# A change to a kernel

A Trainium2 kernel in raw Bass for eight cores. Each change is traced through the code before it is run; then its result is given, and at the end why.

## The inputs

From the reference program:

~~~python
D_MODEL = 1024
BATCH = 2
SEQ = 8192
DEPTH = 2
N_MIXERS = 2
N_ATTN_LAYERS = (DEPTH + 1) // 2
N_GMLP_LAYERS = DEPTH // 2
HEAD_DIM = 64
N_Q_HEADS = D_MODEL // HEAD_DIM
N_KV_HEADS = 4
GQA_GROUP = N_Q_HEADS // N_KV_HEADS
WINDOW = 128
ROPE_THETA = 10000.0
Q_WIDTH = N_Q_HEADS * HEAD_DIM
KV_WIDTH = N_KV_HEADS * HEAD_DIM
QKV_WIDTH = Q_WIDTH + 2 * KV_WIDTH
CHUNK = 128
GMLP_WIDTH = 2 * D_MODEL
N_SGU_GROUPS = 8
SGU_GROUP_DIM = GMLP_WIDTH // N_SGU_GROUPS
N_EXPERT_GROUPS = 4
EXPERTS_PER_GROUP = 8
TOP_K_INNER = 2
EXPERT_FF = D_MODEL // 4
N_MOD = 6
DEEPNORM_ALPHA = (2.0 * DEPTH) ** 0.25
DEEPNORM_BETA = (8.0 * DEPTH) ** -0.25
LN_EPS = 1e-5
kernel_name = "hybrid_swa_sink_gmlp_hmoe_deepnorm_adaln"
def setup_inputs(seed: int = 0) -> dict:
    key = jax.random.key(seed)
    ks = list(jax.random.split(key, 32))
    D = D_MODEL
    def nrm(i, shape, scale):
        return jax.random.normal(ks[i], shape, jnp.float32) * scale
    x = nrm(0, (BATCH, SEQ, D), 1.0)
    c = nrm(1, (BATCH, D), 1.0)
    positions = (jnp.arange(SEQ, dtype=jnp.int32)[None, :]
                 + jax.random.randint(ks[2], (BATCH, 1), 0, 4096, dtype=jnp.int32))
    ada_w = nrm(3, (DEPTH, D, N_MOD * D), 0.2 * D ** -0.5)
    ada_b = nrm(4, (DEPTH, N_MOD * D), 0.02)
    post_ln_g = 1.0 + nrm(5, (DEPTH, 2, D), 0.1)
    post_ln_b = nrm(6, (DEPTH, 2, D), 0.02)
    attn_w_qkv = nrm(7, (N_ATTN_LAYERS, D, QKV_WIDTH), D ** -0.5)
    attn_b_qkv = nrm(8, (N_ATTN_LAYERS, QKV_WIDTH), 0.02)
    attn_sinks = nrm(9, (N_ATTN_LAYERS, N_Q_HEADS), 1.0)
    attn_w_o = nrm(10, (N_ATTN_LAYERS, Q_WIDTH, D), Q_WIDTH ** -0.5 * DEEPNORM_BETA)
    attn_b_o = nrm(11, (N_ATTN_LAYERS, D), 0.02)
    gmlp_w_in = nrm(12, (N_GMLP_LAYERS, D, 2 * GMLP_WIDTH), D ** -0.5)
    gmlp_b_in = nrm(13, (N_GMLP_LAYERS, 2 * GMLP_WIDTH), 0.02)
    gmlp_sgu_ln_g = 1.0 + nrm(14, (N_GMLP_LAYERS, GMLP_WIDTH), 0.1)
    gmlp_sgu_ln_b = nrm(15, (N_GMLP_LAYERS, GMLP_WIDTH), 0.02)
    gmlp_w_s = nrm(16, (N_GMLP_LAYERS, N_SGU_GROUPS, CHUNK, CHUNK), CHUNK ** -0.5)
    gmlp_b_s = 1.0 + nrm(17, (N_GMLP_LAYERS, N_SGU_GROUPS, CHUNK), 0.1)
    gmlp_w_out = nrm(18, (N_GMLP_LAYERS, GMLP_WIDTH, D), GMLP_WIDTH ** -0.5 * DEEPNORM_BETA)
    gmlp_b_out = nrm(19, (N_GMLP_LAYERS, D), 0.02)
    moe_w_group_router = nrm(20, (DEPTH, D, N_EXPERT_GROUPS), D ** -0.5)
    moe_b_group_router = nrm(21, (DEPTH, N_EXPERT_GROUPS), 0.01)
    moe_w_expert_router = nrm(22, (DEPTH, D, N_EXPERT_GROUPS * EXPERTS_PER_GROUP), D ** -0.5)
    moe_b_expert_router = nrm(23, (DEPTH, N_EXPERT_GROUPS * EXPERTS_PER_GROUP), 0.01)
    moe_w_gate_up = nrm(24, (DEPTH, N_EXPERT_GROUPS, EXPERTS_PER_GROUP, D, 2 * EXPERT_FF), D ** -0.5)
    moe_w_down = nrm(25, (DEPTH, N_EXPERT_GROUPS, EXPERTS_PER_GROUP, EXPERT_FF, D),
                     EXPERT_FF ** -0.5 * DEEPNORM_BETA)
    return {"x": x, "c": c, "positions": positions, "ada_w": ada_w, "ada_b": ada_b,
            "post_ln_g": post_ln_g, "post_ln_b": post_ln_b,
            "attn_w_qkv": attn_w_qkv, "attn_b_qkv": attn_b_qkv, "attn_sinks": attn_sinks,
            "attn_w_o": attn_w_o, "attn_b_o": attn_b_o,
            "gmlp_w_in": gmlp_w_in, "gmlp_b_in": gmlp_b_in, "gmlp_sgu_ln_g": gmlp_sgu_ln_g,
            "gmlp_sgu_ln_b": gmlp_sgu_ln_b, "gmlp_w_s": gmlp_w_s, "gmlp_b_s": gmlp_b_s,
            "gmlp_w_out": gmlp_w_out, "gmlp_b_out": gmlp_b_out,
            "moe_w_group_router": moe_w_group_router, "moe_b_group_router": moe_b_group_router,
            "moe_w_expert_router": moe_w_expert_router, "moe_b_expert_router": moe_b_expert_router,
            "moe_w_gate_up": moe_w_gate_up, "moe_w_down": moe_w_down}
~~~

## The kernel

This version passes the check below. Parts that the changes do not touch are left out, as marked.

~~~python
import math
import numpy as np
from contextlib import ExitStack
import concourse.bass as bass
import concourse.mybir as mybir
from concourse.bass_utils import run_bass_kernel_spmd
F32 = mybir.dt.float32
BF16 = mybir.dt.bfloat16
I32 = mybir.dt.int32
AF = mybir.ActivationFunctionType
ALU = mybir.AluOpType
AX = mybir.AxisListType
NT = 16
D = 1024
# ... lines 15 to 20 left out
class Buf:
    __slots__ = ("name", "w", "r", "pw", "pr")
    every = []
    def __init__(self, name):
        Buf.every.append(self)
        self.name = name
        self.w = []
        self.r = {}
        self.pw = []
        self.pr = {}
class Sched:
# ... lines 32 to 71 left out
    def op(self, eng, fn, reads=(), writes=(), joins=(), proc=None):
        proc = proc or eng
        if self.sfx:
            base, proc = proc, proc + self.sfx
            if proc not in self.cnt:
                self._proc(proc, self.isdma[base], base)
        deps = {}
        def dep(p, v):
            if self.base[p] != "pe" or eng != "pe":
                self._add_dep(deps, p, v)
        for b in reads:
            for p, v in b.w:
                dep(p, v)
        for b in writes:
            for p, v in b.w:
                dep(p, v)
            for (p, _), v in b.r.items():
                dep(p, v)
        for b in joins:
            for p, v in b.pw:
                dep(p, v)
            for (p, _), v in list(b.pr.items()) + list(b.r.items()):
                dep(p, v)
        self.cnt[proc] += 1
        c = self.cnt[proc]
        if self.isdma[proc] and c > self.NSLOT:
            self._add_dep(deps, proc, c - self.NSLOT)
        waits = self._mk_waits(eng, deps)
        self.ops.append((eng, fn, waits, proc, c))
        for b in reads:
            b.r[(proc, (c - 1) % self.NSLOT if self.isdma[proc] else 0)] = c
        for b in writes:
            b.pw, b.pr = b.w, b.r
            b.w = [(proc, c)]
            b.r = {}
        for b in joins:
            if not self.isdma[proc]:
                b.w = [q for q in b.w if q[0] != proc]
            b.w.append((proc, c))
        return c
# ... lines 112 to 167 left out
    def emit(self):
# ... lines 169 to 178 left out
        for eng, fn, waits, proc, c in self.ops:
# ... lines 180 to 190 left out
            if fn is None:
                continue
            ins = fn(e)
            if self.isdma[proc]:
                ins.then_inc(sems[(proc, (c - 1) % self.NSLOT)], 16)
            elif c in self.needed[proc]:
                ins.then_inc(sems[proc], c - last_inc[proc])
                last_inc[proc] = c
def build(stop_after=None):
    nc = bass.Bass("TRN2", target_bir_lowering=False)
    def din(name, shape, dt=F32):
        return nc.dram_tensor(name, list(shape), dt, kind="ExternalInput").ap()
    xin = din("xin", [17 * 128, D])
    pos_d = din("pos", [128, 17], I32)
    cT_d = din("cT", [128, 8])
    ident_d = din("ident", [128, 128])
# ... lines 207 to 209 left out
    lng_d = din("post_ln_g", [4, D])
    lnb_d = din("post_ln_b", [4, D])
    lngT_d = din("post_ln_gT", [4, 128, 8])
    lnbT_d = din("post_ln_bT", [4, 128, 8])
    wqkv_d = din("attn_w_qkv", [D, 1536])
    bqkv_d = din("attn_b_qkv", [1, 1536])
    sinks_d = din("attn_sinks", [1, 16])
    wo_d = din("attn_w_o", [D, D])
# ... lines 218 to 224 left out
    bout_d = din("gmlp_b_out", [1, D])
    tokid_d = din("tokid", [128, NT], I32)
    rmask_d = din("rmask", [128, 8])
    wr_d = din("moe_wr", [2, D, 36])
    br_d = din("moe_br", [2, 1, 36])
    wmoe_d = din("moe_w", [2, 32, 128, 6144])
    rconst_d = din("rconst", [128, 76])
    ut_d = din("ut", [128, 128])
# ... lines 233 to 239 stand in the diff
    ys_d = nc.dram_tensor("ys", [8192, D], F32, kind="Internal").ap()
    out_d = nc.dram_tensor("out", [NT * 128, D], F32, kind="ExternalOutput").ap()
    es = ExitStack()
    with es:
        S = Sched(nc, es)
        for p in ("dx", "dw", "dc", "do", "dg", "ds"):
            S.dma_proc(p)
# ... lines 247 to 251 left out
        banks = [es.enter_context(nc.psum_tensor(f"bank{i}", [128, 512], F32)) for i in range(8)]
        bankbf = [b[:].bitcast(BF16) for b in banks]
        PB = [Buf(f"bank{i}") for i in range(8)]
        bank_rr = [0]
        bank_pool = [list(range(8))]
        def next_bank():
            bank_rr[0] += 1
            return bank_pool[0][bank_rr[0] % len(bank_pool[0])]
        x = sb("x", [128, NT, D])
        BX = [Buf(f"x{t}") for t in range(NT)]
        hTf = sb("hT", [128, NT * D], BF16)
# ... lines 263 to 266 left out
        A1 = sb("A1", [128, D]); A0 = sb("A0", [128, D])
        BA1, BA0 = Buf("A1"), Buf("A0")
        gtbm = sb("gtbm", [128, D]); gtbf = sb("gtbf", [128, D])
        Bgtbm, Bgtbf = Buf("gtbm"), Buf("gtbf")
        ident = sb("ident", [128, 128], BF16); Bident = Buf("ident")
        onesrow = sb("onesrow", [128, 128], BF16); Bonesrow = Buf("onesrow")
        cact_rep = sb("cact_rep", [128, 8, 128], BF16); Bcact = Buf("cact")
        ctmp = sb("ctmp", [128, 8]); Bctmp = Buf("ctmp")
        xnbf = sb("xnb", [128, 2 * D], BF16)
        xnb = [xnbf[:, i * D:(i + 1) * D] for i in range(2)]
        Bxnb = [Buf(f"xnb{i}") for i in range(2)]
        st_ = [sb(f"st{i}", [128, 2, 6]) for i in range(2)]
        mvt = sb("mvt", [128, NT, 2]); rstdt = sb("rstdt", [128, NT]); nmr_ = [sb(f"nmr{i}", [128, 1]) for i in range(2)]
# ... lines 280 to 286 stand in the diff
        eps_t = sb("eps_t", [128, 1]); Beps = Buf("eps")
        H1 = [sb(f"H1_{i}", [128, 8]) for i in range(4)]
        H0 = [sb(f"H0_{i}", [128, 8]) for i in range(4)]
        BHa = [Buf(f"Haff{i}") for i in range(4)]
        fmg = sb("fmg", [128, 8]); fmb = sb("fmb", [128, 8])
        Bfmg, Bfmb = Buf("fmg"), Buf("fmb")
        wr = [sb(f"wr{l}", [128, 8, 36], BF16) for l in range(2)]
        brr = [sb(f"brr{l}", [128, 36], BF16) for l in range(2)]
# ... lines 295 to 308 left out
        gid = [g for g, (t0, n) in enumerate(GROUPS) for _ in range(n)]
# ... lines 310 to 336 left out
        hTr = [xnb[i].rearrange("p (k c) -> p k c", k=8) for i in range(2)]
        Bout = Buf("out")
        def dma(eng, proc, out, in_, reads=(), writes=()):
            S.op(eng, lambda e: e.dma_start(out=out, in_=in_), reads=reads, writes=writes, proc=proc)
        def takes_over(dst, src):
            for d in dst:
                for s in src:
# ... lines 344 to 346 left out
        def bc_load(dst, bdst, row_ap, reads=()):
            n = row_ap.shape[-1]
            dma("sp", "dc", dst[:, 0:n], row_ap.to_broadcast([128, n]), reads=reads, writes=[bdst])
        MS = {}
        dma("pool", "dw", ident[:], ident_d, writes=[Bident])
# ... lines 352 to 357 left out
        dma("sp", "dc", ctmp[:], cT_d, writes=[Bctmp])
        dma("sp", "dc", rconst[:], rconst_d, writes=[Brconst])
        S.op("dve", lambda e: e.memset(onesm[:], 1.0), writes=[Bonesm])
        S.op("act", lambda e: e.activation(out=ctmp[:], in_=ctmp[:], func=AF.Silu), reads=[Bctmp], writes=[Bctmp])
        S.op("dve", lambda e: e.tensor_copy(out=cact_rep[:], in_=ctmp[:].unsqueeze(2).to_broadcast([128, 8, 128])),
             reads=[Bctmp], writes=[Bcact])
        def haff_combine(idx, ln_idx, sc, sh, bsrc):
            rd = bsrc
            if ln_idx is None:
                S.op("dve", lambda e: e.tensor_copy(out=H1[idx][:], in_=sc), reads=rd, writes=[BHa[idx]])
                S.op("dve", lambda e: e.tensor_copy(out=H0[idx][:], in_=sh), reads=rd, writes=[BHa[idx]])
            else:
                dma("sp", "dc", fmg[:], lngT_d[ln_idx], writes=[Bfmg])
                dma("sp", "dc", fmb[:], lnbT_d[ln_idx], writes=[Bfmb])
# ... lines 372 to 377 left out
        def make_aset(ln_idx, bias_row, gtb, bgtb, scale=ALPHA):
            bc_load(A1, BA1, lng_d[ln_idx:ln_idx + 1, :])
            bc_load(A0, BA0, lnb_d[ln_idx:ln_idx + 1, :])
            if scale != 1.0:
                S.op("dve", lambda e: e.tensor_scalar(out=A1[:], in0=A1[:], scalar1=scale, scalar2=None, op0=ALU.mult),
                     reads=[BA1], writes=[BA1])
            if bias_row is None:
                if scale != 1.0:
                    S.op("dve", lambda e: e.tensor_scalar(out=A0[:], in0=A0[:], scalar1=scale, scalar2=None, op0=ALU.mult),
                         reads=[BA0], writes=[BA0])
            else:
                vt, bvt = MS["vecT"], MS["BvecT"]
                bc_load(vt, bvt, bias_row)
                S.op("dve", lambda e: e.tensor_tensor(out=vt[:], in0=vt[:], in1=gtb[:], op=ALU.mult),
                     reads=[bvt, bgtb], writes=[bvt])
                S.op("dve", lambda e: e.scalar_tensor_tensor(out=A0[:], in0=A0[:], scalar=scale, in1=vt[:],
                                                             op0=ALU.mult, op1=ALU.add),
                     reads=[BA0, bvt], writes=[BA0])
        def router_logits(l, t, hr, bhr):
            bk = next_bank()
# ... lines 398 to 405 left out
        def vop(fn, reads=(), writes=()):
            S.op("dve", fn, reads=list(reads) + [Brs], writes=list(writes) + [Brs])
        def argmax_onehot(src, m, oh, n, riota, ot):
            g_ = src.shape[1]
            vop(lambda e: e.tensor_reduce(out=m, in_=src, axis=AX.X, op=ALU.max))
            vop(lambda e: e.tensor_tensor(out=oh, in0=src, in1=m.unsqueeze(2).to_broadcast([128, g_, n]),
                                          op=ALU.is_equal))
            vop(lambda e: e.tensor_tensor(out=oh, in0=oh, in1=riota.unsqueeze(1).to_broadcast([128, g_, n]),
                                          op=ALU.mult), reads=[Brconst])
            vop(lambda e: e.tensor_reduce(out=ot, in_=oh, axis=AX.X, op=ALU.max))
            vop(lambda e: e.tensor_tensor(out=oh, in0=oh, in1=ot.unsqueeze(2).to_broadcast([128, g_, n]),
# ... lines 417 to 422 left out
        def route_a(g):
# ... lines 424 to 435 left out
            S.op("dve", lambda e: e.tensor_tensor(out=gex, in0=gex, in1=glm.unsqueeze(2).to_broadcast([128, n, 4]),
                                                  op=ALU.subtract), reads=[Brs, bg], writes=[bg])
            vop(lambda e: e.tensor_tensor(
                out=s4.rearrange("p t (g e) -> p t g e", g=4), in0=lg[:, ts, 4:36].rearrange("p t (g e) -> p t g e", g=4),
                in1=go.unsqueeze(3).to_broadcast([128, n, 4, 8]), op=ALU.mult), reads=[Blg[g]])
# ... lines 441 to 445 left out
            for k, o in ((0, o1), (1, o2)):
                S.op("dve", (lambda k=k, o=o: lambda e: e.tensor_tensor(
                    out=oh12[:, k, ts, :].rearrange("p t (g e) -> p t g e", g=4),
                    in0=go.unsqueeze(3).to_broadcast([128, n, 4, 8]),
# ... lines 450 to 484 left out
        def route_c(g, l):
# ... lines 486 to 495 left out
            vop(lambda e: e.tensor_tensor(out=rt, in0=oh12[:, :, ts, :],
                                          in1=ps.unsqueeze(1).to_broadcast([128, 2, n, 32]), op=ALU.mult), reads=[Boh12])
            vop(lambda e: e.tensor_reduce(out=rk_, in_=rt, axis=AX.X, op=ALU.add))
            vop(lambda e: e.tensor_tensor(
                out=rt, in0=oh12[:, :, ts, :],
                in1=rconst[:, 12:44].unsqueeze(1).unsqueeze(1).to_broadcast([128, 2, n, 32]),
# ... lines 502 to 510 left out
            vop(lambda e: e.tensor_tensor(out=hi_, in0=hi_, in1=tr, op=ALU.subtract), reads=[Brconst])
# ... lines 512 to 521 left out
        def route_d(g):
            t0, n = GROUPS[g]
            for t in range(t0, t0 + n):
                for k in range(2):
                    c = k * NT + t
                    S.op("pool", (lambda t=t, c=c: lambda e: e.indirect_dma_start(
                        out=tab_d, out_offset=bass.IndirectOffsetOnAxis(ap=idx[:, c:c + 1], axis=0),
                        in_=tokid[:, t:t + 1], in_offset=None))(),
                         reads=[Btokid, Bidx[g]], writes=[Bsc[c]], proc="dg")
        def route_step(t, l):
            for d, fns in ((2, (route_d, route_w)), (1, (route_e, route_b, route_c)), (0, (route_a,))):
                u = t - d
                if 0 <= u < NT and (u == NT - 1 or gid[u + 1] != gid[u]):
                    for fn in fns:
                        if fn is route_c:
# ... lines 537 to 548 left out
        def rsqrt(dst, bdst, var, bvar):
            S.op("pool", lambda e: e.tensor_tensor(out=dst, in0=var, in1=eps_t[:], op=ALU.add),
                 reads=[bvar, Beps], writes=[bdst])
            S.op("pool", lambda e: e.tensor_tensor(out=dst, in0=dst, in1=mhalf[:], op=ALU.pow),
                 reads=[bdst, Beps], writes=[bdst])
        def ln_xhat(t, dst, bdst):
# ... lines 555 to 560 left out
            S.op("act", lambda e: e.activation(out=dst, in_=xa, func=AF.Identity, scale=rstdt[:, t:t + 1], bias=nmr[:]),
                 reads=[bxa, Brstd_[t], Bnmr], writes=[bdst])
        def affine(t):
            xa, bxa = xv[t]
            S.op("dve", lambda e: e.scalar_tensor_tensor(out=xa, in0=xa, scalar=mvt[:, t, 0:1], in1=A1[:],
                                                         op0=ALU.subtract, op1=ALU.mult),
                 reads=[bxa, Bmv_[t], BA1], writes=[bxa])
            S.op("dve", lambda e: e.scalar_tensor_tensor(out=xa, in0=xa, scalar=rstdt[:, t:t + 1], in1=A0[:],
                                                         op0=ALU.mult, op1=ALU.add),
                 reads=[bxa, Brstd_[t], BA0], writes=[bxa])
        def store_xh(t, src, bsrc):
            dma("sp", "ds", xh_d[t * 128:(t + 1) * 128, :], src, reads=[bsrc], writes=[Bxh[t]])
        def finalize_b(t, i, haff, hdst=None, bhdst=None, parked=False, on_act=4, src=None):
            bks = [next_bank(), next_bank()]
            sv, bsv = src if src is not None else (None, None) if i is None else (xnb[i], Bxnb[i])
            for k in range(8):
                if parked:
                    S.op("pe", (lambda k=k: lambda e: e.matmul(
                        banks[bks[k // 4]][:, (k % 4) * 128:(k % 4 + 1) * 128], hT[:, t, k, :], ident[:],
                        start=True, stop=True))(),
                         reads=[BH[t], Bident], writes=[PB[bks[k // 4]]])
                    continue
                S.op("pe", (lambda k=k: lambda e: e.matmul(
                    banks[bks[k // 4]][:, (k % 4) * 128:(k % 4 + 1) * 128], sv[:, k * 128:(k + 1) * 128], ident[:],
                    start=True, stop=True))(),
                     reads=[bsv, Bident], writes=[PB[bks[k // 4]]])
            hd = hT[:, t, :, :] if hdst is None else hdst
            bhd = BH[t] if bhdst is None else bhdst
            for k in range(8):
                src = banks[bks[k // 4]][:, (k % 4) * 128:(k % 4 + 1) * 128]
                w = dict(writes=[bhd]) if k == 0 else dict(joins=[bhd])
                if k < on_act:
                    S.op("act", (lambda k=k, src=src: lambda e: e.activation(
                        out=hd[:, k, :], in_=src, func=AF.Identity,
                        scale=H1[haff][:, k:k + 1], bias=H0[haff][:, k:k + 1]))(),
                         reads=[PB[bks[k // 4]], BHa[haff]], **w)
                else:
                    S.op("dve", (lambda k=k, src=src: lambda e: e.tensor_scalar(
                        out=hd[:, k, :], in0=src, scalar1=H1[haff][:, k:k + 1], scalar2=H0[haff][:, k:k + 1],
                        op0=ALU.mult, op1=ALU.add))(),
                         reads=[PB[bks[1]], BHa[haff]], **w)
        def dump_and_end():
            for t in range(NT):
                dma("sp", "do", out_d[t * 128:(t + 1) * 128, :], x[:, t, :], reads=[BX[t]], writes=[Bout])
            S.wait_all("sp", [Bout])
# ... lines 606 to 620 left out
        def moe_conv(l):
            ex = next(conv[l], None)
            if ex is not None:
                dma("pool", "dw", wb_d[l, ex], wmoe_d[l, ex], writes=[Bwb[l][ex]])
        def moe_load(l, ex):
            v, b = wslot(l, ex)
            if ex in CAST[l]:
                dma("sp", "ds", v, wb_d[l, ex], reads=[Bwb[l][ex]], writes=[b])
            else:
                dma("pool", "dw", v, wmoe_d[l, ex], writes=[b])
        def ov_load(l, ex):
            dma("pool", "dw", W[:, (ex % 4) * 6144:(ex % 4 + 1) * 6144], wmoe_d[l, ex], writes=[BW[ex % 4]])
        def moe_fold(ex):
            _, wdn = moe_views(ex % 4)
            S.op("pool", lambda e: e.tensor_tensor(out=wdn, in0=wdn, in1=gtbf[:].unsqueeze(1).to_broadcast([128, 2, D]),
                                                   op=ALU.mult), reads=[BW[ex % 4], Bgtbf], writes=[BW[ex % 4]])
        stg1 = [a[:].bitcast(BF16).rearrange("p (k n) -> p k n", k=8) for a in (A1, A0)]
        Bstg1 = [BA1, BA0]
        def ada_issue(l, j, nb, buf, bbuf):
            dma("pool", "dw", buf.rearrange("p k n -> p (k n)"), adaP_d[l, j, nb], writes=[bbuf])
        def ada_consume(l, j, nb, buf, bbuf, bias, bbias, then):
            bk = next_bank()
# ... lines 643 to 647 left out
                         reads=[Bcact, bbuf], writes=[PB[bk]])
            c = j * 8 + nb * 2
            S.op("dve", lambda e: e.scalar_tensor_tensor(
                out=adfm[:, c:c + 2], in0=banks[bk][:, 0:2], scalar=(0.0 if j in (0, 3) else 1.0),
                in1=bias[:, c:c + 2], op0=ALU.add, op1=ALU.add), reads=[PB[bk], bbias], writes=[Badfm[j]])
            if nb < 3:
                return
            if j in (0, 3):
# ... lines 656 to 662 stand in the diff
                    allow_slow_non_contiguous=True),
                     reads=[Badfm[j]], writes=[Bmod[r]], proc="dc")
            if then is not None:
                then()
        def mods_rest(bias0, bbias0):
            chunks = [(l, j, nb) for l, j in ((0, 5), (1, 1), (1, 0), (1, 4), (1, 3), (1, 2), (1, 5)) for nb in range(4)]
            def issue(n):
                l, j, nb = chunks[n]
# ... lines 671 to 673 left out
            for n in range(len(chunks)):
                l, j, nb = chunks[n]
                b, bb = (bias0, bbias0) if l == 0 else (adabT, BadabT)
# ... lines 677 to 682 left out
        with esA:
# ... lines 684 to 694 left out
            boT = sb("boT", [128, 8]); BboT = Buf("boT")
            bhi = sb("bhi", [128, 8]); bhi16 = sb("bhi16", [128, 8], BF16); Bbhi = Buf("bhi")
# ... lines 697 to 712 left out
            borow, Bborow = gtf16[:, 1024:2048], Buf("borow")
# ... lines 714 to 724 left out
            gtrow, Bgtrow = A1[:], BA1
# ... lines 726 to 733 left out
            def early_consume(n, then=None):
                ada_consume(0, *early[n], *spot[n], adab0, Badab0, then)
            def x_load(t):
                if t >= 6:
                    takes_over([BX[t]], [Bch_x[t - 6]])
                dma("sp", "dx", x[:, t, :], xin[(t + 1) * 128:(t + 2) * 128, :], writes=[BX[t]])
            S.op("dve", lambda e: e.memset(bqkv[:], 0.0), writes=[Bbqkv])
            S.op("dve", lambda e: e.memset(kpad[:], 0.0), writes=[Bkpad])
            for i in range(3):
                S.op("dve", (lambda i=i: lambda e: e.memset(Vaug[i][:], 1.0))(), writes=[BV[i]])
            dma("sp", "dc", posi, pos_d, writes=[Bpos])
            dma("sp", "dc", invf, invf_d, writes=[Binvf])
# ... lines 746 to 752 stand in the diff
            dma("sp", "dc", adabT[:], adabT_d[1], writes=[BadabT])
            S.op("dve", lambda e: e.memset(slots[:], 0), writes=[Bslots])
            dma("sp", "dc", tab_d.rearrange("(p n) o -> p (n o)", p=128), slots[:], reads=[Bslots], writes=Bsc)
            x_load(0); x_load(1)
            dma("pool", "dw", bqkv[0:1, :], bqkv_d, writes=[Bbqkv])
            for n in range(8):
                early_issue(n)
            for h in range(2):
                dma("pool", "dw", Wqkv[:, 4 * h:4 * h + 4, :],
                    wqkv_d[h * 512:(h + 1) * 512, :].rearrange("(k p) n -> p k n", p=128), writes=[BWqkv[h]])
            for t in range(2, 6):
                S.op("sp", (lambda t=t: lambda e: e.dma_start(out=x[:, t, :], in_=xin[(t + 1) * 128:(t + 2) * 128, :]))(),
                     reads=[BWqkv[0]], writes=[BX[t]], proc="dx")
            dma("pool", "dw", maskb[:], masks_d.rearrange("m p n -> p m n"), writes=[Bmask])
            for n in range(8, 12):
                early_issue(n)
            for h in range(2):
                dma("pool", "dw", Wo[:, 4 * h:4 * h + 4, :],
# ... lines 771 to 773 left out
            dma("pool", "dw", utm[:], ut_d, writes=[Butm])
            for l in range(2):
                dma("pool", "dw", brr[l][0:1, :], br_d[l], writes=[Bwr[l]])
                dma("pool", "dw", wr[l][:], wr_d[l].rearrange("(k p) n -> p k n", p=128), writes=[Bwr[l]])
            S.op("dve", lambda e: e.tensor_copy(out=posf, in_=posi), reads=[Bpos], writes=[Bpos])
            S.op("dve", lambda e: e.tensor_tensor(out=ang, in0=posf.unsqueeze(2).to_broadcast([128, 17, 32]),
                                                  in1=invf.unsqueeze(1).to_broadcast([128, 17, 32]), op=ALU.mult),
                 reads=[Bpos, Binvf], writes=[Bang])
            def sin_of(dst, bdst, shift):
                if shift != 0.0:
                    S.op("dve", lambda e: e.tensor_scalar(out=dst[:], in0=ang, scalar1=shift, scalar2=None, op0=ALU.add),
                         reads=[Bang], writes=[bdst])
                    a_src, ba = dst[:], bdst
# ... lines 787 to 791 left out
                S.op("dve", lambda e: e.scalar_tensor_tensor(out=dst[:], in0=kf, scalar=-C1, in1=a_src,
                                                             op0=ALU.mult, op1=ALU.add), reads=[Bkf, ba], writes=[bdst])
                S.op("dve", lambda e: e.scalar_tensor_tensor(out=dst[:], in0=kf, scalar=-C2, in1=dst[:],
                                                             op0=ALU.mult, op1=ALU.add), reads=[Bkf, bdst], writes=[bdst])
                S.op("dve", lambda e: e.tensor_scalar(out=dst[:], in0=dst[:], scalar1=3.1415925, scalar2=-3.1415925,
                                                      op0=ALU.min, op1=ALU.max), reads=[bdst], writes=[bdst])
                S.op("act", lambda e: e.activation(out=dst[:], in_=dst[:], func=AF.Sin), reads=[bdst], writes=[bdst])
# ... lines 799 to 803 left out
            with ExitStack():
                def pro_copy(t):
                    if t < NT:
                        src, bsrc = (xh, Bqk32) if t < 0 else (x[:, t, :], BX[t])
                        S.op("act", lambda e: e.activation(out=xb, in_=src, func=AF.Copy), reads=[bsrc], writes=[Bxb])
                def pro(t):
                    if t < 0:
                        finalize_b(t, None, 0, hdst=hTh, bhdst=BhTh, src=(xb, Bxb))
                    elif t < NT:
                        finalize_b(t, None, 0, src=(xb, Bxb))
                def X1(t):
# ... lines 815 to 830 left out
                    for nb, bk in qb:
                        if nb < 2:
                            S.op("act", (lambda nb=nb, bk=bk: lambda e: e.activation(
                                out=qk32[:, nb * 8:(nb + 1) * 8, :], in_=banks[bk][:].rearrange("p (h d) -> p h d", d=64),
                                func=AF.Copy))(), reads=[PB[bk]], writes=[Bqk32])
                        else:
                            S.op("act", (lambda bk=bk: lambda e: e.activation(
                                out=qk32[:, 16:20, :], in_=banks[bk][:, 0:256].rearrange("p (h d) -> p h d", d=64),
                                func=AF.Copy))(), reads=[PB[bk]], writes=[Bqk32])
                            S.op("act", (lambda bk=bk: lambda e: e.activation(
                                out=vcur[:, :, 0:64], in_=banks[bk][:, 256:512].rearrange("p (h d) -> p h d", d=64),
                                func=AF.Copy))(), reads=[PB[bk]], writes=[bvcur])
                def rope(t):
# ... lines 844 to 848 left out
                    cb = cosT[:, tt, :].unsqueeze(1).to_broadcast([128, nh, 32])
                    sbc = sinT[:, tt, :].unsqueeze(1).to_broadcast([128, nh, 32])
# ... lines 851 to 854 left out
                    if not halo:
                        S.op("dve", lambda e: e.tensor_tensor(out=rot[:, 0:16, 0:32], in0=tA[:, 0:16, :], in1=tB[:, 0:16, :],
                                                              op=ALU.subtract), reads=[BtA, BtB], writes=[Brot])
                    for half in range(2):
                        S.op("dve", (lambda half=half: lambda e: e.tensor_tensor(
                            out=kpad[:, :, half, half * 64:half * 64 + 32], in0=tA[:, 16:20, :], in1=tB[:, 16:20, :],
                            op=ALU.subtract))(), reads=[BtA, BtB], writes=[Bkpad])
# ... lines 862 to 872 left out
                def X2k(t):
                    cur = (t + 1) % 2
                    tb = [next_bank(), next_bank()]
                    for v in range(8):
                        S.op("pe", (lambda v=v: lambda e: e.matmul(
                            banks[tb[v // 4]][:, (v % 4) * 128:(v % 4 + 1) * 128], kpad[:, v // 2, v % 2, :], ident[:],
                            start=True, stop=True))(),
                             reads=[Bkpad, Bident], writes=[PB[tb[v // 4]]])
                    for hb in range(2):
                        S.op("act", (lambda hb=hb: lambda e: e.activation(
                            out=kT[cur][:, hb * 4:(hb + 1) * 4, :], in_=banks[tb[hb]][:].rearrange("p (v c) -> p v c", v=4),
                            func=AF.Copy))(), reads=[PB[tb[hb]]], writes=[BkT[cur]])
                def X2q(t):
                    tb = [next_bank(), next_bank()]
                    for j in range(8):
                        S.op("pe", (lambda j=j: lambda e: e.matmul(
                            banks[tb[j // 4]][:, (j % 4) * 128:(j % 4 + 1) * 128], rot2[:, j * 128:(j + 1) * 128], ident[:],
                            start=True, stop=True))(),
                             reads=[Brot, Bident], writes=[PB[tb[j // 4]]])
# ... lines 892 to 895 left out
                def Y1(t, between):
# ... lines 897 to 904 left out
                    def scores(g):
                        pi = g % 2
                        for blk, (ktile, bkt, mi) in enumerate([(kT[prv], BkT[prv], 2 if first_tile else 1),
# ... lines 908 to 910 left out
                            S.op("pe", (lambda bk=bk, mi=mi: lambda e: e.matmul(
                                banks[bk][:].rearrange("p (a c) -> p a c", a=4), ident[:],
                                maskb[:, mi, :].unsqueeze(1).to_broadcast([128, 4, 128]), start=True, stop=False))(),
                                 reads=[Bident, Bmask], writes=[PB[bk]])
# ... lines 915 to 923 left out
                    def pv(g):
                        pi = g % 2
                        for i in range(4):
# ... lines 927 to 929 left out
                            for blk, (vt, bvt) in enumerate([(vprv, bvprv), (vcur, bvcur)]):
# ... lines 931 to 934 left out
                    def norm(b3):
# ... lines 936 to 943 left out
                        S.op("dve", lambda e: e.tensor_tensor(
                            out=ao[:, hs:hs + n, :], in0=ov[:, :, 0:64],
                            in1=dent[:, hs:hs + n].unsqueeze(2).to_broadcast([128, n, 64]), op=ALU.mult),
# ... lines 947 to 957 left out
                def Y2a(t):
                    tb = [next_bank(), next_bank()]
                    for j in range(8):
                        S.op("pe", (lambda j=j: lambda e: e.matmul(
                            banks[tb[j // 4]][:, (j % 4) * 128:(j % 4 + 1) * 128], ao2[:, j * 128:(j + 1) * 128], ident[:],
                            start=True, stop=True))(),
                             reads=[Bao, Bident], writes=[PB[tb[j // 4]]])
                    for hb in range(2):
                        S.op("act", (lambda hb=hb: lambda e: e.activation(
                            out=aoT[:, hb * 4:(hb + 1) * 4, :], in_=banks[tb[hb]][:].rearrange("p (v c) -> p v c", v=4),
                            func=AF.Copy))(), reads=[PB[tb[hb]]], writes=[BaoT])
                def Y2b(t):
                    for nb in range(2):
                        bk = 4 + nb
                        for k in range(8):
                            S.op("pe", (lambda k=k, nb=nb, bk=bk: lambda e: e.matmul(
                                banks[bk][:], aoT[:, k, :], Wo[:, k, nb * 512:(nb + 1) * 512], start=(k == 0), stop=False))(),
                                 reads=[BaoT, BWo_[k // 2]], writes=[PB[bk]])
                        S.op("pe", (lambda nb=nb, bk=bk: lambda e: e.matmul(
                            banks[bk][:], sel2[:], borow[:, nb * 512:(nb + 1) * 512], start=False, stop=True))(),
                             reads=[Bsel2, Bborow], writes=[PB[bk]])
# ... lines 979 to 999 stand in the diff
                    w = Wo[:, 2 * k2:2 * k2 + 2, :]
                    S.op("pool", lambda e: e.tensor_tensor(
                        out=w, in0=w, in1=gtrow.unsqueeze(1).to_broadcast([128, 2, D]), op=ALU.mult),
                         reads=[BWo_[k2], Bgtrow], writes=[BWo_[k2]])
                for n in range(8):
                    early_consume(n)
                for n in range(8):
# ... lines 1007 to 1010 left out
                X1(-1); rope(-1)
                X1(0)
                X2k(-1)
                rope(0)
                pro_copy(1); pro(1)
                X2k(0); X2q(0)
                pro_copy(2); pro(2)
# ... lines 1018 to 1036 stand in the diff
                        next(job1, None)
                    if t >= 2:
                        moe_conv(0)
                    if t == NT - 1:
                        takes_over(BW[0:2], BWqkv)
                        moe_load(0, 0); moe_load(0, 1)
# ... lines 1043 to 1050 stand in the diff
                        takes_over(BW[2:4], BWo_ + BkT + BPT)
# ... lines 1052 to 1061 stand in the diff
                        for n in range(8, NT):
                            x_load(n)
                    if t == 1:
                        job1 = mods_rest(adab0, Badab0)
                        next(job1)
                    if 0 <= t - 1 < NT:
                        ln_stats(t - 1)
                    if 0 <= t - 2 < NT:
                        router_logits(0, t - 2, hTr[t % 2], Bxnb[t % 2])
                    if 0 <= t - 1 < NT:
                        ln_xhat(t - 1, hTf[:, (t - 1) * D:t * D], BH[t - 1])
                        store_xh(t - 1, hTf[:, (t - 1) * D:t * D], BH[t - 1])
                    route_step(t - 2, 0)
                    if t == NT - 1:
                        for _ in job1:
                            pass
                        make_aset(0, None, None, None)
                    if t == NT:
                        takes_over([Bgtbf], [Bxb, Bborow])
                        bc_load(gtbf, Bgtbf, mod_d[3:4, :], reads=[Bmod[3]])
# ... lines 1082 to 1084 left out
            att_bufs = [Bcos, Bsin, BhTh, Bbqkv, Besink, Bmask, Badab0, Brm, Bsel2, BboT, Bbhi, Bqk32, Brot, BtA, BtB, Bkpad, Bdent] + BV
# ... lines 1086 to 1097 left out
        def moe_overflow(l, haff):
# ... lines 1099 to 1103 left out
            actT = [xnb[i][:, 0:256].rearrange("p (j c) -> p j c", j=2) for i in range(2)]
            BactT = [Buf(f"oactT{i}") for i in range(2)]
            S.region(f"ov{l}", flag[0:1, l:l + 1], Bflag)
            for t in range(NT):
                if l == 1:
                    dma("sp", "dx", x[:, t, :], xd_d[t * 128:(t + 1) * 128, :], reads=[Bxd[t]], writes=[BX[t]])
                dma("sp", "ds", hTf[:, t * D:(t + 1) * D], xh_d[t * 128:(t + 1) * 128, :], reads=[Bxh[t]], writes=[BH[t]])
# ... lines 1111 to 1113 left out
            S.op("dve", lambda e: e.memset(A1[:], 1.0), writes=[BA1])
            S.op("dve", lambda e: e.memset(A0[:], 0.0), writes=[BA0])
            for t in range(NT):
                finalize_b(t, None, haff, parked=True)
            wov = rb[:].rearrange("p (k t) -> p k t", k=2)
            S.op("dve", lambda e: e.tensor_tensor(out=wov, in0=wraw, in1=wsel[:], op=ALU.subtract),
# ... lines 1120 to 1147 left out
            def TR(i):
                si = i % 2
                bk = TB[si]
                for j in range(2):
                    S.op("pe", (lambda j=j: lambda e: e.matmul(
                        banks[bk][:, j * 128:(j + 1) * 128], actb[si][:, j * 128:(j + 1) * 128], ident[:],
                        start=True, stop=True))(),
                         reads=[Bact[si], Bident], writes=[PB[bk]])
                S.op("act", lambda e: e.activation(out=actT[si], in_=banks[bk][:, 0:256].rearrange("p (j c) -> p j c", j=2),
                                                   func=AF.Copy), reads=[PB[bk]], writes=[BactT[si]])
# ... lines 1158 to 1182 left out
            if l == 1:
                for t in range(NT):
                    dma("sp", "dx", xd_d[t * 128:(t + 1) * 128, :], x[:, t, :], reads=[BX[t]], writes=[Bxd[t]])
# ... lines 1186 to 1190 left out
        def moe_phase(l, haff, hook):
            ysb = ysb2 + [Z[:, 3776:5824].rearrange("p (j d) -> p j d", j=2)]
            moe_overflow(l, haff)
            dma("sp", "ds", slots[:, 0:64], tab_d[0:8192, :].rearrange("(p n) o -> p (n o)", p=128),
                reads=Bsc, writes=[Bslots])
            def load_rows(e_):
                for j in range(2 if e_ < 32 else 0):
                    w = dict(writes=[Bhrow[e_ % 4]]) if j == 0 else dict(joins=[Bhrow[e_ % 4]])
                    S.op("pool", (lambda j=j: lambda e: e.indirect_dma_start(
                        out=hrow[e_ % 4][:, j, :], out_offset=None, in_=xh_d,
                        in_offset=bass.IndirectOffsetOnAxis(ap=slots[:, 2 * e_ + j:2 * e_ + j + 1], axis=0)))(),
                         reads=[Bslots] + Bxh, proc="dg", **w)
            def T(e_, half):
                i = e_ % 2
                for b2 in range(2):
                    for k2 in range(2):
                        k = half * 4 + b2 * 2 + k2
                        for j in range(2):
                            S.op("pe", (lambda k=k, j=j, b2=b2, k2=k2: lambda e: e.matmul(
                                banks[b2][:, k2 * 256 + j * 128:k2 * 256 + (j + 1) * 128],
                                hrow[e_ % 4][:, j, k * 128:(k + 1) * 128], ident[:], start=True, stop=True))(),
                                 reads=[Bhrow[e_ % 4], Bident], writes=[PB[b2]])
                for b2 in range(2):
                    for k2 in range(2):
                        k = half * 4 + b2 * 2 + k2
                        src = banks[b2][:, k2 * 256:(k2 + 1) * 256]
                        if b2 == 0:
                            S.op("act", (lambda k=k, src=src: lambda e: e.activation(
                                out=hTe[i][:, k, :], in_=src, func=AF.Identity,
                                scale=H1[haff][:, k:k + 1], bias=H0[haff][:, k:k + 1]))(),
                                 reads=[PB[b2], BHa[haff]], writes=[BhTe[i][k]])
                        else:
                            S.op("dve", (lambda k=k, src=src: lambda e: e.tensor_scalar(
# ... lines 1224 to 1624 left out
        S.wait_all("sp", [Bout])
# ... lines 1626 to 1727 left out
~~~

## The check

Each version is built for the chip and then run in the instruction-level simulator with its race detector on. The run must end, and the outputs must be finite and agree with the reference within bounds. A version can fail by a data race, a semaphore race, a deadlock, NaN or inf, wrong values, a read of memory that it has not written, or a refusal by the build. The simulator fills memory that was never written with NaN and refuses most reads of bytes that still belong to an earlier tile.

## Change 1, to the kernel above

~~~diff
--- before.py
+++ after.py
@@ -233,7 +233,7 @@
     xh_d = nc.dram_tensor("xh", [NT * 128, D], BF16, kind="Internal").ap()
     xd_d = nc.dram_tensor("xd", [NT * 128, D], F32, kind="Internal").ap()
     tab_d = nc.dram_tensor("tab", [8192 + 4096, 1], I32, kind="Internal").ap()
-    mod_d = nc.dram_tensor("mod", [6, D], F32, kind="Internal").ap()
+    mod_d = nc.dram_tensor("mod", [4, D], F32, kind="Internal").ap()
     adaP_d = din("adaP", [2, 6, 4, 128, 2048])
     adabT_d = din("adabT", [2, 128, 48])
     wb_d = nc.dram_tensor("wb", [2, 32, 128, 6144], BF16, kind="Internal").ap()
@@ -280,7 +280,7 @@
         Bst_ = [Buf(f"st{i}") for i in range(2)]; Bmv_ = [Buf(f"mv{t}") for t in range(NT)]
         Brstd_ = [Buf(f"rstd{t}") for t in range(NT)]
         adfm = sb("adfm", [128, 48]); adabT = sb("adabT", [128, 48])
-        Badfm, BadabT, Bmod = [Buf(f"adfm{j}") for j in range(6)], Buf("adabT"), [Buf(f"mod{i}") for i in range(6)]
+        Badfm, BadabT, Bmod = [Buf(f"adfm{j}") for j in range(6)], Buf("adabT"), [Buf(f"mod{i}") for i in range(4)]
         Bnmr_ = [Buf(f"nmr{i}") for i in range(2)]
         fin_i = [0]
         mhalf = sb("mhalf", [128, 1])
@@ -656,7 +656,7 @@
                 i = 2 * l + j // 3
                 haff_combine(i, i - 1 if i else None, adfm[:, (j + 1) * 8:(j + 2) * 8],
                              adfm[:, j * 8:(j + 1) * 8], [Badfm[j + 1], Badfm[j]])
-            if j in (2, 5):
+            if j in (2, 5) and (l, j) != (0, 2):
                 r = 2 * (1 - l) + j // 3
                 S.op("sp", lambda e: e.dma_start(
                     out=mod_d[r].rearrange("(k p) -> p k", p=128), in_=adfm[:, j * 8:(j + 1) * 8],
@@ -746,7 +746,6 @@
             dma("sp", "dc", adab0[:], adabT_d[0], writes=[Badab0])
             dma("sp", "dc", rm[:], rmask_d, writes=[Brm])
             dma("sp", "dc", boT[:], boT_d, writes=[BboT])
-            S.op("dve", lambda e: e.memset(borow, 0.0), writes=[Bborow])
             bc_load(esink, Besink, sinks_d)
             dma("sp", "dx", xh, xin[0:128, :], writes=[Bqk32])
             dma("sp", "dc", tokid[:], tokid_d, writes=[Btokid])
@@ -979,21 +978,40 @@
                         S.op("dve", (lambda nb=nb, bk=bk: lambda e: e.scalar_tensor_tensor(
                             out=x[:, t, nb * 512:(nb + 1) * 512], in0=x[:, t, nb * 512:(nb + 1) * 512], scalar=ALPHA,
                             in1=banks[bk][:], op0=ALU.mult, op1=ALU.add))(), reads=[BX[t], PB[bk]], writes=[BX[t]])
-                def row_store(r, src, bsrc):
-                    S.op("sp", lambda e: e.dma_start(out=mod_d[r].rearrange("(k p) -> p k", p=128), in_=src,
-                                                     allow_slow_non_contiguous=True),
-                         reads=[bsrc], writes=[Bmod[r]], proc="dc")
+                def row_of(lhs, blhs, dst, bdst):
+                    for nb in range(2):
+                        bk = next_bank()
+                        for k in range(4):
+                            for i, a in enumerate(lhs):
+                                S.op("pe", (lambda k=k, a=a, i=i, bk=bk, nb=nb: lambda e: e.matmul(
+                                    banks[bk][:, k * 128:(k + 1) * 128], a[:, 4 * nb + k, :], ident[:],
+                                    start=(i == 0), stop=(i == len(lhs) - 1)))(),
+                                     reads=[blhs, Bident], writes=[PB[bk]])
+                        S.op("act", (lambda nb=nb, bk=bk: lambda e: e.activation(
+                            out=dst[:, nb * 512:(nb + 1) * 512], in_=banks[bk][:], func=AF.Copy))(),
+                             reads=[PB[bk]], writes=[bdst])
+                def halves(src, bsrc):
+                    S.op("dve", lambda e: e.tensor_copy(out=bhi16[:], in_=src), reads=[bsrc], writes=[Bbhi])
+                    S.op("dve", lambda e: e.tensor_copy(out=bhi[:], in_=bhi16[:]), reads=[Bbhi], writes=[Bbhi])
+                    S.op("dve", lambda e: e.tensor_tensor(out=src, in0=src, in1=bhi[:], op=ALU.subtract),
+                         reads=[bsrc, Bbhi], writes=[bsrc])
                 def gate_row():
-                    bc_load(A1, BA1, mod_d[2:3, :], reads=[Bmod[2]])
-                    S.op("dve", lambda e: e.tensor_tensor(out=boT[:], in0=boT[:], in1=adfm[:, 16:24], op=ALU.mult),
+                    gh = A0[:].bitcast(BF16).rearrange("p (i k c) -> p i k c", i=2, k=8)
+                    bl = xnb[0].rearrange("p (k c) -> p k c", k=8)
+                    g8 = adfm[:, 16:24]
+                    S.op("dve", lambda e: e.tensor_tensor(out=boT[:], in0=boT[:], in1=g8, op=ALU.mult),
                          reads=[BboT, Badfm[2]], writes=[BboT])
-                    S.op("dve", lambda e: e.tensor_copy(out=bhi16[:], in_=boT[:]), reads=[BboT], writes=[Bbhi])
-                    S.op("dve", lambda e: e.tensor_copy(out=bhi[:], in_=bhi16[:]), reads=[Bbhi], writes=[Bbhi])
-                    S.op("dve", lambda e: e.tensor_tensor(out=boT[:], in0=boT[:], in1=bhi[:], op=ALU.subtract),
-                         reads=[BboT, Bbhi], writes=[BboT])
-                    row_store(4, bhi[:], Bbhi)
-                    row_store(5, boT[:], BboT)
-                    dma("pool", "dw", borow[0:2, :], mod_d[4:6, :], reads=Bmod[4:6], writes=[Bborow])
+                    halves(g8, Badfm[2])
+                    S.op("dve", lambda e: e.tensor_copy(out=gh[:, 0], in_=bhi16[:].unsqueeze(2).to_broadcast([128, 8, 128])),
+                         reads=[Bbhi], writes=[BA0])
+                    S.op("dve", lambda e: e.tensor_copy(out=gh[:, 1], in_=g8.unsqueeze(2).to_broadcast([128, 8, 128])),
+                         reads=[Badfm[2]], writes=[BA0])
+                    row_of([gh[:, 0], gh[:, 1]], BA0, A1, BA1)
+                    S.op("dve", lambda e: e.memset(bl, 0.0), writes=[Bxnb[0]])
+                    halves(boT[:], BboT)
+                    S.op("dve", lambda e: e.tensor_copy(out=bl[:, :, 0], in_=bhi16[:]), reads=[Bbhi], writes=[Bxnb[0]])
+                    S.op("dve", lambda e: e.tensor_copy(out=bl[:, :, 1], in_=boT[:]), reads=[BboT], writes=[Bxnb[0]])
+                    row_of([bl], Bxnb[0], borow, Bborow)
                     for k2 in range(4):
                         fold(k2)
                 def fold(k2):
@@ -1018,19 +1036,25 @@
                 pro_copy(3); pro(3)
                 takes_over(Blg + [Brs, Boh12, Bwraw, Bv12] + Bgw, [Bang, Bki, Bkf, Bpos, Binvf])
                 job1 = None
+                def fin(t):
+                    finalize_b(t, None, 1, hdst=hTr[t % 2], bhdst=Bxnb[t % 2], parked=True, on_act=4)
                 for t in range(NT + 4):
                     def between(g):
                         if g == 0:
                             if t >= 1:
                                 Y2a(t - 1)
-                        if g == 1 and job1 is not None:
+                        if g == 1 and t == 0:
+                            for n in range(8, 12):
+                                early_consume(n, gate_row if n == 11 else None)
+                            x_load(6); x_load(7)
+                        if g == 1 and 0 <= t - 2 < NT:
+                            fin(t - 2)
+                        if g == 2 and job1 is not None:
                             next(job1, None)
                         if g == 2 and t + 1 < NT:
                             X2k(t + 1)
                     if t + 1 < NT:
                         X1(t + 1)
-                    if 0 <= t - 2 < NT:
-                        finalize_b(t - 2, None, 1, hdst=hTr[t % 2], bhdst=Bxnb[t % 2], parked=True, on_act=8)
                     if t + 1 < NT:
                         rope(t + 1)
                     if job1 is not None:
@@ -1043,8 +1067,11 @@
                     if t < NT:
                         Y1(t, between)
                         pro_copy(t + 4); pro(t + 4)
-                    elif t - 1 < NT:
-                        Y2a(t - 1)
+                    else:
+                        if t - 1 < NT:
+                            Y2a(t - 1)
+                        if t - 2 < NT:
+                            fin(t - 2)
                     if 0 <= t - 1 < NT:
                         Y2b(t - 1)
                     if t == NT:
@@ -1052,10 +1079,6 @@
                         moe_load(0, 2); moe_load(0, 3)
                     if t + 1 < NT:
                         X2q(t + 1)
-                    if t == 0:
-                        for n in range(8, 12):
-                            early_consume(n, gate_row if n == 11 else None)
-                        x_load(6); x_load(7)
                     if t == 1:
                         for n in range(12, 20):
                             early_consume(n)
~~~

### Trace

1. The hunks, in order.
   - `mod_d` goes from 6 rows to 4.
   - `Bmod` goes from 6 entries to 4.
   - `ada_consume` no longer stores a row for (l, j) = (0, 2).
   - The zero memset of `borow` goes.
   - `row_store`, the reload of `A1` and the DMA into `borow[0:2, :]` go. `row_of` (PE into `next_bank()`, ACT out), `halves`, and a `gate_row` using `A0`, `xnb[0]`, `A1`, `bhi16`, `bhi`, `boT` and `adfm[:, 16:24]` come in.
   - `fin(t)` wraps `finalize_b` with `on_act=4` instead of 8 and moves from before `rope(t + 1)` into `between(1)`. The in-`Y1` step of `job1` moves from g == 1 to g == 2.
   - For t >= NT, `fin` runs after `Y2a`.
   - Chunks 8 to 11, `gate_row` and `x_load(6)`, `x_load(7)` move from after `X2q(1)` into `between(1)` at t = 0.

2. Is a dropped DRAM row still indexed? The remaining stores use `r = 2 * (1 - l) + j // 3`: (0,5) gives 3, (1,2) gives 0, (1,5) gives 1. All fit in 4 rows. The removed (0,2) gave 2, and its printed reader was `bc_load(A1, BA1, mod_d[2:3, :], ...)`, also removed. Rows 4 and 5 had only `row_store` and the `borow` load. The printed `mod_d[3:4, :]` read remains written. No printed reader of row 2 is left; the omitted lines cannot be checked.

3. Does `row_of` produce the gate row? `gh` is `A0` as bf16: 1024 fp32 make 2048 elements, equal to 2 * 8 * 128. `gh[:, i]` is [128, 8, 128]. A matmul is `lhsT.T @ rhs`, so with `a[:, 4 * nb + k, :]` and `ident`, out[m, c] = a[c, 4nb+k, m]. Every column m holds the same value, hence each of 128 rows receives g[c, 4nb+k] at column nb*512 + k*128 + c. That is the old `(k p)` order, replicated as the broadcast load did. First trip: nb 0, k 0, columns 0..127; middle: nb 1, k 0, columns 512..639; last: nb 1, k 3, columns 896..1023. The layout agrees.

4. Can the repeated `start=True` in one bank lose data? The nest is k outside, i inside. For k = 0 the hi matmul starts and the lo matmul stops before k = 1 starts. The next start clears the bits of the 2 KiB bank but no data, as the Trainium skill's PSUM page says, and k = 0 receives no further addition. For k = 1, hi overwrites and lo adds. Matmuls complete in program order. Each group is closed before the next clears bits, so the sum is hi + lo.

5. Is the precision lost? `halves` rounds src to bf16, widens it into `bhi`, and subtracts, leaving the residual in src. `g8` then holds the residual, which is rounded into `gh[:, 1]`. The sum carries about 16 bits in fp32 PSUM, and ACT copies it to fp32 `A1`. Since `g8` is destroyed, the order matters: `boT * g8` is traced before `halves(g8, Badfm[2])`, and the final gate value is already in place because `then` runs after nb == 3. The suppressed store no longer reads it, and layer 1 rewrites columns 16:24 later under `Badfm[2]`. Values hold.

6. Who initialises `borow` without the memset? `sel2[:]` times `borow[:, ...]` contracts over all 128 partitions, so rows 2..127 must be finite. `bl` is zeroed whole, then column 0 gets `bhi16` and column 1 gets the `boT` residual. out[m, c] = bl[c, k, m]: row 0 hi, row 1 lo, rows 2..127 zero. ACT copies 512 columns twice, covering 128 x 1024. The first printed matmul use is `Y2b(0)` at t = 1, after `gate_row` at t = 0, with `Bborow` declared on both sides. All bytes are covered.

7. Are the scratch reuses ordered? In `gate_row` `bhi16` is written, read by the `gh` copy, then rewritten for `boT`, under `Bbhi` each time. `A0` is written by DVE and read by PE under `BA0`; `A1` is written by ACT and read by the pool folds through `Bgtrow`, which is `BA1`. `job1` begins at t = 1 and stages into `A1`/`A0` under the same `Bstg1` names, so its DMA waits for PE and the folds. `xnb[0]` is under `Bxnb[0]`, next written by `fin(0)` at t = 2. The spots of early chunks are in omitted lines; if one of 8..11 overlaps these, its consuming PE reads precede a DVE read of the PSUM result, and the new writes are DVE or depend on DVE. Nothing printed leaves an access bare.

8. Does `fin` inside `Y1` see its input and deliver in time? Iteration t = 2: `fin(0)` forms tile index through its argument, so `hdst=hTr[0]`, input `BH[0]`. `ln_xhat(0)` was traced at iteration 1. `router_logits(0, t - 2, hTr[t % 2])` follows `Y1` and reads `hTr[0]`. Parity agrees, since (t-2) % 2 equals t % 2. Middle: t = 9 uses tile 7, slot 1. Last: t = 16 and 17 take the else branch, tiles 14 and 15; `Y2a(15)` only at t = 16. At t = 2..15 exactly one `fin` runs, so 16 in all. H1[1] comes from chunks 12..19 at t = 1.

9. Does `on_act=4` collide in PSUM or miss a wait? k = 0..3 go to ACT from `bks[0]`, k = 4..7 to DVE from `bks[1]`; the DVE branch declares `PB[bks[1]]`, which matches k // 4 == 1. Two successive `next_bank()` values differ. The DVE joins take deps from `pw`, `pr` and `r`, and append their own entry to `b.w`; the reader waits for both engines. No bank is shared.

10. Can the eight extra `next_bank()` calls inside `Y1(0)` overwrite a live bank? Four come from `ada_consume`, four from `row_of`. A wrap would hurt only a bank whose reader is traced after `between(1)`. The placement of `between`, the PV banks and the pool setting during attention are in omitted lines. Printed facts: `Y2b` uses fixed 4 and 5, and passing code already draws two banks in `between(0)` and two in `between(2)`, pointing to a restricted pool with PV accumulators outside it. This remains the main uncertainty, with no printed failure.

11. Deadlock and legality. Every dependency points to an earlier traced op, so moving blocks cannot form a cycle. PE reads bf16 from SBUF, ACT and DVE read PSUM, and pool touches only SBUF. The `Wo` folds are traced at t = 0 before `Y2b(0)` at t = 1. `x_load(6)` and `x_load(7)` still follow the consumption of chunks 8..11 and precede their use.

12. Weighing: the riskiest new access is `row_of` rotating PSUM banks in the middle of `Y1(0)`. Its ordering closes through `PB[bk]` in `reads` and `writes`; bank lifetime rests on omitted lines. The `borow` coverage closes on `S.op("dve", lambda e: e.memset(bl, 0.0), ...)`. The forecast is a pass.

Verdict before the run: it passes the check (chance of passing: 85 in 100).

### Result

The version passed the check.

## Why change 1 passed

A near version failed with a data race:

~~~text
PsumBankConflict: PSUM bank conflict (core 0): PE WRITE(bank7) and the earlier Activation READ(bank7) both use PSUM bank 7, partitions 0-31, and nothing orders them: the earlier instruction is Activation instruction #50 and engine PE is only synchronized with Activation instructions through #47.
Prior Instruction I-829 : ACT Activation out=[dt.float32@sb4_A1_set:[[1024, 128], [1, 512]]] in=[dt.float32@bank7_set:[[512, 128], [1, 512]], 0, 1, 0] func=ActivationFunctionType.Copy  update:S[s_act]+=2
[cut]
~~~

From that version to this one:

~~~diff
--- before.py
+++ after.py
@@ -984,5 +984,5 @@
                         for k in range(4):
                             for i, a in enumerate(lhs):
-                                S.op("pe", (lambda k=k, a=a, i=i: lambda e: e.matmul(
+                                S.op("pe", (lambda k=k, a=a, i=i, bk=bk, nb=nb: lambda e: e.matmul(
                                     banks[bk][:, k * 128:(k + 1) * 128], a[:, 4 * nb + k, :], ident[:],
                                     start=(i == 0), stop=(i == len(lhs) - 1)))(),
~~~

`S.op` only records its function. `emit` calls it later, at `ins = fn(e)`, while the waits come from `reads` and `writes` evaluated at trace time. `row_of` rebinds `bk` and `nb` on its second trip, so a matmul lambda must freeze both. This version does, with `lambda k=k, a=a, i=i, bk=bk, nb=nb:`, so each matmul writes the bank named in `writes=[PB[bk]]` and reads its own `a[:, 4 * nb + k, :]`.

The near version froze only `k`, `a` and `i`. By emission `nb` was 1 and `bk` the second bank of that call. First-half matmuls therefore wrote the second bank, while their waits guarded the first. The message fits: a PE write to bank7 against an ACT Copy from bank7 into A1, ACT instruction #50, with PE synchronized only through #47. The writer is likely a first-half matmul of the second `row_of` call, the one for `borow`; the message does not name its source line. The same slip would also have given the first-half matmuls the columns of `nb` = 1.

The deciding rule, late binding against trace-time dependencies, comes from the code. The bank rule comes from the message and the Trainium skill's PSUM page. `src` and `dst` are parameters of `halves` and `row_of` that are not rebound.

On a chip. No chip run of this version is shown, and a pass in the simulator leaves that open.

The trace in hindsight. The forecast was right. Steps 3, 4, 6 and 12 carried it, but steps 3 and 12 took for granted that each matmul uses the `bk` and `nb` of its own trip. No step checked what the deferred lambda captures, which is the risk the near version exposes. Recounted: eight bank draws, sixteen `fin` calls, rows 3, 0 and 1 all hold. Step 10 rested on left-out lines for the pool and where `between` is called, and steps 2 and 7 partly did so. The pass settles, for the simulator only, that no live bank was overwritten.

To carry over. When instructions are recorded as lambdas inside a loop and emitted later, check that every loop-changed name in the body, bank and index alike, is bound as a default argument, because the declared dependencies use the trace-time value.
